# Sharing the fp32r low-part split of the PEER weight units between VectorE and GpSimd

A Trainium2 kernel in raw Bass, reviewed for correctness before it was run.

## The reference

~~~python
import jax, jax.numpy as jnp
from jax import lax
import numpy as np
D_MODEL = 2048
BATCH = 1
SEQ = 512
DEPTH = 1
D_PLE = 256
RMS_EPS = 1e-6
POOL_WINDOWS = (2, 4, 8, 16)
N_POOL_GROUPS = 4
POOL_GROUP_DIM = 128
D_POOL = N_POOL_GROUPS * POOL_GROUP_DIM
N_HEADS = 12
QK_NOPE_DIM = 128
QK_ROPE_DIM = 64
QK_HEAD_DIM = QK_NOPE_DIM + QK_ROPE_DIM
V_HEAD_DIM = 128
Q_LORA_RANK = 512
KV_LORA_RANK = 512
D_ATTN = N_HEADS * V_HEAD_DIM
ROPE_THETA = 10000.0
Q_BLOCK = 128
D_MIX = D_POOL + D_ATTN
D_IN = D_POOL + Q_LORA_RANK + KV_LORA_RANK + QK_ROPE_DIM
PEER_HEADS = 8
PEER_N_KEYS = 128
PEER_N_EXPERTS = PEER_N_KEYS * PEER_N_KEYS
PEER_TOPK = 16
PEER_HALF_DIM = 128
PEER_QUERY_DIM = 2 * PEER_HALF_DIM
PEER_TOKEN_CHUNK = 128
PEER_V_SCALE = 0.5
kernel_name = "hymba_pool_mla_peer_block"
def rmsnorm(x, g):
    xf = x.astype(jnp.float32)
    y = xf * lax.rsqrt(jnp.mean(xf * xf, axis=-1, keepdims=True) + RMS_EPS)
    return (y * g.astype(jnp.float32)).astype(x.dtype)
def rope_tables(positions):
    inv_freq = ROPE_THETA ** (-jnp.arange(0, QK_ROPE_DIM, 2, dtype=jnp.float32) / QK_ROPE_DIM)
    ang = positions.astype(jnp.float32)[..., None] * inv_freq
    return jnp.cos(ang), jnp.sin(ang)
def apply_rope(x, cos, sin):
    half = x.shape[-1] // 2
    x1, x2 = x[..., :half], x[..., half:]
    c = cos.astype(x.dtype)
    s = sin.astype(x.dtype)
    return jnp.concatenate([x1 * c - x2 * s, x2 * c + x1 * s], axis=-1)
def pool_mixer(xp, pool_w, pool_scale):
    b, s, _ = xp.shape
    xg = xp.astype(jnp.float32).reshape(b, s, N_POOL_GROUPS, POOL_GROUP_DIM)
    csum = jnp.cumsum(xg, axis=1)
    t = jnp.arange(s)
    outs = []
    for gi, w in enumerate(POOL_WINDOWS):
        c = csum[:, :, gi]
        lag = jnp.pad(c[:, :s - w], ((0, 0), (w, 0), (0, 0)))
        cnt = jnp.minimum(t + 1, w).astype(jnp.float32)[None, :, None]
        outs.append((c - lag) / cnt - xg[:, :, gi])
    pooled = jnp.stack(outs, axis=2).astype(xp.dtype)
    mixed = jnp.einsum('bsgc,gcd->bsgd', pooled, pool_w).reshape(b, s, D_POOL)
    return mixed * pool_scale
def mla_attention(q_c, kv_c, k_r, q_norm_g, w_uq, kv_norm_g, w_ukv, cos, sin):
    b, s, _ = q_c.shape
    q = (rmsnorm(q_c, q_norm_g) @ w_uq).reshape(b, s, N_HEADS, QK_HEAD_DIM)
    q_nope = q[..., :QK_NOPE_DIM]
    q_rope = apply_rope(q[..., QK_NOPE_DIM:], cos[:, :, None], sin[:, :, None])
    kv = (rmsnorm(kv_c, kv_norm_g) @ w_ukv).reshape(b, s, N_HEADS, QK_NOPE_DIM + V_HEAD_DIM)
    k_nope = kv[..., :QK_NOPE_DIM]
    v = kv[..., QK_NOPE_DIM:]
    k_rope = apply_rope(k_r, cos, sin)
    scale = QK_HEAD_DIM ** -0.5
    outs = []
    for qb in range(s // Q_BLOCK):
        q0 = qb * Q_BLOCK
        kend = q0 + Q_BLOCK
        sc = (jnp.einsum('bqhd,bkhd->bhqk', q_nope[:, q0:kend], k_nope[:, :kend])
              + jnp.einsum('bqhr,bkr->bhqk', q_rope[:, q0:kend], k_rope[:, :kend]))
        sc = sc.astype(jnp.float32) * scale
        causal = jnp.arange(kend)[None, :] <= (q0 + jnp.arange(Q_BLOCK))[:, None]
        sc = jnp.where(causal, sc, jnp.float32(-1e30))
        pr = jax.nn.softmax(sc, axis=-1).astype(v.dtype)
        outs.append(jnp.einsum('bhqk,bkhd->bqhd', pr, v[:, :kend]))
    o = jnp.concatenate(outs, axis=1)
    return o.reshape(b, s, D_ATTN)
def peer_ffn(xn, wq, sub_keys, u, v):
    b, s, d = xn.shape
    t = b * s
    xt = xn.reshape(t, d)
    q = (xt @ wq).reshape(t, PEER_HEADS, 2, PEER_HALF_DIM)
    sc = jnp.einsum('thpc,hpnc->thpn', q, sub_keys).astype(jnp.float32)
    top_v, top_i = lax.top_k(sc, PEER_TOPK)
    kk = PEER_TOPK * PEER_TOPK
    cand_v = (top_v[:, :, 0, :, None] + top_v[:, :, 1, None, :]).reshape(t, PEER_HEADS, kk)
    cand_id = (top_i[:, :, 0, :, None] * PEER_N_KEYS + top_i[:, :, 1, None, :]).reshape(t, PEER_HEADS, kk)
    best_v, best_pos = lax.top_k(cand_v, PEER_TOPK)
    expert = jnp.take_along_axis(cand_id, best_pos, axis=-1)
    gate = jax.nn.softmax(best_v, axis=-1).astype(xn.dtype)
    n_chunks = t // PEER_TOKEN_CHUNK
    def chunk_fn(args):
        xc, ec, gc = args
        hc = jnp.einsum('cd,chkd->chk', xc, u[ec])
        ac = gc * jax.nn.gelu(hc)
        return jnp.einsum('chk,chkd->cd', ac, v[ec])
    out = lax.map(chunk_fn, (
        xt.reshape(n_chunks, PEER_TOKEN_CHUNK, d),
        expert.reshape(n_chunks, PEER_TOKEN_CHUNK, PEER_HEADS, PEER_TOPK),
        gate.reshape(n_chunks, PEER_TOKEN_CHUNK, PEER_HEADS, PEER_TOPK)))
    return out.reshape(b, s, d)
def setup_inputs(seed: int = 0) -> dict:
    key = jax.random.key(seed)
    ks = jax.random.split(key, 24)
    f32 = jnp.float32
    nrm = lambda k, shape, sc: jax.random.normal(k, shape, f32) * sc
    gain = lambda k, shape: 1.0 + 0.02 * jax.random.normal(k, shape, f32)
    L = DEPTH
    return {
        "x": jax.random.normal(ks[0], (BATCH, SEQ, D_MODEL), f32),
        "p": jax.random.normal(ks[1], (DEPTH, BATCH, SEQ, D_PLE), f32),
        "positions": jnp.broadcast_to(jnp.arange(SEQ, dtype=jnp.int32), (BATCH, SEQ)),
        "mix_norm_g": gain(ks[2], (L, D_MODEL)),
        "w_in": nrm(ks[3], (L, D_MODEL, D_IN), D_MODEL ** -0.5),
        "pool_w": nrm(ks[4], (L, N_POOL_GROUPS, POOL_GROUP_DIM, POOL_GROUP_DIM), POOL_GROUP_DIM ** -0.5),
        "pool_scale": gain(ks[5], (L, D_POOL)),
        "q_norm_g": gain(ks[6], (L, Q_LORA_RANK)),
        "w_uq": nrm(ks[7], (L, Q_LORA_RANK, N_HEADS * QK_HEAD_DIM), Q_LORA_RANK ** -0.5),
        "kv_norm_g": gain(ks[8], (L, KV_LORA_RANK)),
        "w_ukv": nrm(ks[9], (L, KV_LORA_RANK, N_HEADS * (QK_NOPE_DIM + V_HEAD_DIM)), KV_LORA_RANK ** -0.5),
        "w_o": nrm(ks[10], (L, D_MIX, D_MODEL), D_MIX ** -0.5),
        "ffn_norm_g": gain(ks[11], (L, D_MODEL)),
        "peer_wq": nrm(ks[12], (L, D_MODEL, PEER_HEADS * PEER_QUERY_DIM), D_MODEL ** -0.5),
        "peer_sub_keys": nrm(ks[13], (L, PEER_HEADS, 2, PEER_N_KEYS, PEER_HALF_DIM), PEER_HALF_DIM ** -0.5),
        "peer_u": nrm(ks[14], (L, PEER_N_EXPERTS, D_MODEL), D_MODEL ** -0.5),
        "peer_v": nrm(ks[15], (L, PEER_N_EXPERTS, D_MODEL), PEER_V_SCALE),
        "ple_norm_g": gain(ks[16], (L, D_MODEL)),
        "ple_w_gate": nrm(ks[17], (L, D_MODEL, D_MODEL), D_MODEL ** -0.5),
        "ple_w_proj": nrm(ks[18], (L, D_PLE, D_MODEL), D_PLE ** -0.5),
        "final_norm_g": gain(ks[19], (D_MODEL,)),
    }
def reference(x, p, positions, mix_norm_g, w_in, pool_w, pool_scale, q_norm_g, w_uq,
              kv_norm_g, w_ukv, w_o, ffn_norm_g, peer_wq, peer_sub_keys, peer_u, peer_v,
              ple_norm_g, ple_w_gate, ple_w_proj, final_norm_g):
    cos, sin = rope_tables(positions)
    h = x
    o1 = D_POOL
    o2 = o1 + Q_LORA_RANK
    o3 = o2 + KV_LORA_RANK
    for i in range(DEPTH):
        z = rmsnorm(h, mix_norm_g[i]) @ w_in[i]
        y_pool = pool_mixer(z[..., :o1], pool_w[i], pool_scale[i])
        y_attn = mla_attention(z[..., o1:o2], z[..., o2:o3], z[..., o3:],
                               q_norm_g[i], w_uq[i], kv_norm_g[i], w_ukv[i], cos, sin)
        h = h + jnp.concatenate([y_pool, y_attn], axis=-1) @ w_o[i]
        h = h + peer_ffn(rmsnorm(h, ffn_norm_g[i]), peer_wq[i], peer_sub_keys[i], peer_u[i], peer_v[i])
        gate = jax.nn.sigmoid(rmsnorm(h, ple_norm_g[i]) @ ple_w_gate[i])
        h = h + gate * (p[i] @ ple_w_proj[i])
    return rmsnorm(h, final_norm_g)
_drawn_inputs = setup_inputs
def setup_inputs(seed=0):
    import zlib
    import numpy as np
    out = dict(_drawn_inputs(seed))
    spreads = {}
    factors = {'pool_scale': 18.488,
     'q_norm_g': 5.738,
     'kv_norm_g': 4.477,
     'ple_norm_g': 64.0,
     'final_norm_g': 8.472,
     'ffn_norm_g': 5.907}
    for name, (base, spread) in spreads.items():
        noise = np.random.default_rng([zlib.crc32(name.encode()), seed]).standard_normal(out[name].shape)
        drawn = base * np.exp(spread * noise) if base else spread * noise
        out[name] = __import__('jax').numpy.asarray(drawn.astype(out[name].dtype))
    for name, factor in factors.items():
        out[name] = (out[name] * factor).astype(out[name].dtype)
    return out
~~~

## The kernel before

This version passed the check below.

Parts that the change does not touch are left out, as marked.

~~~python
from contextlib import ExitStack
import concourse.bass as bass
import numpy as np
from concourse import mybir
F32 = mybir.dt.float32
F32R = mybir.dt.float32r
BF16 = mybir.dt.bfloat16
U32 = mybir.dt.uint32
I32 = mybir.dt.int32
ALU = mybir.AluOpType
ACT = mybir.ActivationFunctionType
AX = mybir.AxisListType
P = 128
T = 512
D = 2048
DC = D // P
TC = T // P
EPS = 1e-6
HEADS = 12
LC = 512 // P
QK = 192
SCALE = QK ** -0.5
WINDOWS = (2, 4, 8, 16)
PH = 8
TOPK = 16
NK = 128
HK = PH * TOPK
D_PLE = 256
U_IN = 0
N_IN = 13
U_HEAD0 = U_IN + N_IN
HEAD_HALF = 6
U_V = U_HEAD0 + 1
N_V = HEADS // 4
U_HEAD = U_V + N_V - 1
U_WO = U_HEAD + HEADS
U_WQ = U_WO + DC
GROUP = 4
N_GROUPS = NK // GROUP
U_ALONE = U_WQ + 2 * PH + 2 * (PH - 1)
ALONE = 3
U_BLOCK = U_ALONE + ALONE
U_PEER = U_WQ + 2 * PH + N_GROUPS
PER_GROUP = 7
N_PEER = PER_GROUP * N_GROUPS
U_PROJ = U_PEER + N_PEER
U_GATE = U_PROJ + 2
C_IDENT, C_IOTA, C_MASK, C_DUP = 0, 128, 256, 384
C_GAIN = 512
G_MIX, G_FFN, G_PLE, G_FIN, G_Q, G_KV, G_POOL = (C_GAIN + o for o in (0, 16, 32, 48, 64, 68, 72))
N_GAIN = 76
TB = 32
N_TB = T // TB
OH = 8
def build_block(nc, x_t, p_t, positions, gains, consts, rope_cols, pool_inv, w_in, pool_w, w_head, w_v,
                w_o, w_q, keys, u_t, v, w_proj, w_gate, out_t):
    ctx = ExitStack()
    with ctx:
        base = (nc.sbuf_base + 63) // 64 * 64
        h_dram = nc.dram_tensor("spilled_scores", (N_GROUPS, P, T), F32, kind="Internal").ap()
        g_dram = nc.dram_tensor("gate_matrix", (N_TB, P, NK, TB), F32, kind="Internal").ap()
        def at(name, offset, shape, dtype=F32):
            return nc.alloc_sbuf_tensor_at(name, shape, dtype, offset=base + offset)
        K = 1024
        raw = [at(f"raw{s}", 4 * K * s, [P, 8, P]) for s in range(2)]
        w_hi = [at(f"w_hi{s}", (8 + 8 * s) * K, [P, 16, P], F32R) for s in range(2)]
        w_lo = [at(f"w_lo{s}", (24 + 8 * s) * K, [P, 16, P], F32R) for s in range(2)]
        h_at, one, two, rest = 40 * K, 72 * K, 136 * K, 200 * K
        h = at("h", h_at, [P, DC, T])
# ... lines 70 to 150 left out
        bank = [ctx.enter_context(nc.psum_tensor(f"bank{i}", [P, T], F32)) for i in range(8)]
        def sem(name):
            return ctx.enter_context(nc.semaphore(name))
        raw_loaded = [sem(f"raw_loaded{s}") for s in range(2)]
        hi_ready = sem("hi_ready")
        lo_ready = sem("lo_ready")
        weights_used = sem("weights_used")
        const_in = sem("const_in")
# ... lines 159 to 235 left out
        PER_TOPK = 20
        ROPE_STEPS = 11
        ACC = DC + 1
# ... lines 239 to 242 left out
        def chunk(tensor, n):
            if isinstance(n, int):
                return tensor[:, n, :]
            return tensor[:, bass.ds(n, 1), :].rearrange("p a t -> p (a t)")
        def peer_unit(g, k):
            return g * PER_GROUP + U_PEER + 1 + k
        def peer_slot(k, par):
            return (U_PEER + 1 + k + par) % 2
        def spilled(n):
            return n * GROUP + GROUP - 1
        block = ctx.enter_context(nc.Block())
        @block.sync
        def _(sp):
            def load_unit(u, halves, parts=(0, 1)):
                for s in parts:
                    if not isinstance(u, int) or u > 0:
                        sp.wait_ge(lo_ready, 2 * u - 1 + s)
                    dst, src = halves(s)
                    sp.dma_start(dst, src).then_inc(raw_loaded[s], 16)
            def packed(w, n):
                return lambda s: (raw[s][:, :, :], w[n, :, 8 * s:8 * s + 8, :])
            def v_part(g, quarter):
                vr = v.rearrange("(g m e) (q c) -> g q e m c", g=N_GROUPS, m=GROUP, q=4)
                return lambda s: (raw[s][:, :, :].rearrange("p (m c) e -> p m (c e)", m=2),
                                  vr[g, quarter, :, 2 * s:2 * s + 2, :])
            sp.dma_start(gain[:, :], gains).then_inc(small_in, 16)
# ... lines 269 to 282 left out
            def head_w(n):
                return lambda s: (raw[s][:, 0:HEAD_HALF, :], w_head[n, :, HEAD_HALF * s:HEAD_HALF * (s + 1), :])
            load_unit(U_HEAD0, head_w(0))
            for n in range(N_V):
# ... lines 287 to 308 left out
            with sp.Fori(0, N_TB // 2 - 2) as b2:
                for s in range(2):
                    load_unit(2 * b2 + s + U_BLOCK + 2, packed(u_t, spilled(2 * b2 + s + 2 * PH + 3)))
                    store_block(2 * b2 + s, s)
            load_unit(U_PEER - 1, packed(u_t, spilled(N_GROUPS - 1)))
            store_block(N_TB - 4, 0)
            for n in range(3):
                load_unit(U_PEER + n, packed(u_t, n))
                store_block(N_TB - 3 + n, (n + 1) % 2)
            for s in range(2):
# ... lines 319 to 325 left out
            def peer_group(g, par, first=False, last=False):
                if not first:
                    for m in range(1, GROUP - 1):
                        load_unit(peer_unit(g, m - 1), packed(u_t, g * GROUP + m))
                if first:
                    load_unit(peer_unit(g, 2), packed(u_t, (g + 1) * GROUP))
                    load_g(g + 1, 1 - par)
                elif not last:
                    sp.wait_ge(e_gated, GROUP * g)
                    load_g(g + 1, 1 - par)
                    load_unit(peer_unit(g, 2), packed(u_t, (g + 1) * GROUP))
                for q in range(4):
                    load_unit(peer_unit(g, 3 + q - (1 if last else 0)), v_part(g, q))
            load_g(0, 0)
            peer_group(0, 0, first=True)
# ... lines 341 to 347 left out
            for n in range(2):
                load_unit(U_PROJ + n, packed(w_proj, n))
            with sp.Fori(0, DC) as n:
                load_unit(n + U_GATE, packed(w_gate, n))
# ... lines 352 to 356 left out
        def _(pe):
            def passes(out, blk, slot, m_hi, m_lo, first, last):
                pe.matmul(out, w_hi[slot][:, blk, :], m_hi, start=first, stop=False)
                pe.matmul(out, w_hi[slot][:, blk, :], m_lo, start=False, stop=False)
                return pe.matmul(out, w_lo[slot][:, blk, :], m_hi, start=False, stop=last)
            def half_in(u, s):
                pe.wait_ge(lo_ready, 2 * u + 1 + s)
            def unit(u, slot, out, x_hi, x_lo, before=None, quarter_done=None):
                for b in range(16):
# ... lines 366 to 460 left out
            def values(n):
                slot = (U_V + n) % 2
                for t in range(TC):
# ... lines 464 to 469 left out
                    for c in range(LC):
                        if t == 0 and c % 2 == 0:
                            half_in(U_V + n, c // 2)
                        hi_c = w_hi[slot][:, 4 * c:4 * c + 4, :].rearrange("p h d -> p (h d)")
                        lo_c = w_lo[slot][:, 4 * c:4 * c + 4, :].rearrange("p h d -> p (h d)")
                        pe.matmul(out, l_hi[1][:, c, ts], hi_c, start=(c == 0), stop=False)
                        pe.matmul(out, l_hi[1][:, c, ts], lo_c, start=False, stop=False)
# ... lines 477 to 571 left out
            g_block(N_TB - 2, 0)
            unit(U_PEER, U_PEER % 2, bank[0], x2_hi, x2_lo, quarter_done=groups(N_TB - 1))
            def first_product(u, slot, b, scaled):
                if scaled is not None:
# ... lines 576 to 590 left out
            def peer_group(g, par, first=False, last=False):
                for k, scaled in enumerate((g * GROUP, g * GROUP + 1, g * GROUP + 2)[:2 if last else 3]):
                    first_product(peer_unit(g, k), peer_slot(k, par), (1 + k + par) % 2,
                                  scaled=None if first and k == 0 else scaled)
                for q in range(4):
                    k = 3 + q - (1 if last else 0)
                    second_product(g, par, q, peer_unit(g, k), peer_slot(k, par), first)
            peer_group(0, 0, first=True)
            peer_group(1, 1)
# ... lines 600 to 605 left out
            for n in range(DC):
                u, b = U_PROJ + n // 8, n % 8 * 2
                if n % 4 == 0:
                    half_in(u, n // 4 % 2)
# ... lines 610 to 630 left out
        def _(act):
            def hi(u, slot, halves=(0, 1), n=8):
                for s in halves:
                    act.wait_ge(raw_loaded[s], 16 * u + 16)
                    if s == 0 and not (isinstance(u, int) and u < 2):
                        act.wait_ge(weights_used, u - 1)
                    act.activation(w_hi[slot][:, 8 * s:8 * s + n, :], raw[s][:, 0:n, :], ACT.Copy)\
                       .then_inc(hi_ready, 1)
            def alone():
                act.wait_ge(small_in, 16)
# ... lines 641 to 644 left out
            for i in range(4):
                if i < 2:
                    hi(0, 0, halves=(i,))
                act.wait_ge(x_in[i], 16)
                for c in range(4 * i, 4 * i + 4):
# ... lines 650 to 796 left out
            def g_block(b, s, last=False):
                g_evict(b, s, 0)
                hi(b + U_BLOCK + 1, (U_BLOCK + 1 + s) % 2, halves=(0,))
                g_evict(b, s, 1)
                hi(b + U_BLOCK + 1, (U_BLOCK + 1 + s) % 2, halves=(1,))
                g_evict(b, s, 2)
                if not last:
# ... lines 804 to 830 left out
            def peer_group(g, par, first=False, last=False):
                p = g * GROUP + 1
                if first:
                    hi(peer_unit(g, 1), peer_slot(1, par))
                    gelu(0)
                    hi(peer_unit(g, 2), peer_slot(2, par))
                    gated_hi(0, a_slot(0, par))
                    activate(p, a_slot(1, par))
                else:
                    hi(peer_unit(g, 1), peer_slot(1, par))
                    activate(p, a_slot(1, par))
                    hi(peer_unit(g, 2), peer_slot(2, par))
                activate(p + 1, a_slot(3, par))
                activate(p + 2, a_slot(2, par))
                if not last:
                    hi(peer_unit(g, 3), peer_slot(3, par))
                    activate(p + 3, a_slot(0, 1 - par))
                for q in range(4):
                    k = 4 + q - (1 if last else 0)
                    hi(peer_unit(g, k), peer_slot(k, par))
                    if last:
                        for c in range(4 * q, 4 * q + 4):
# ... lines 853 to 864 left out
            peer_group(N_GROUPS - 1, 1, last=True)
            hi(U_PROJ + 1, (U_PROJ + 1) % 2)
            for n in range(0, DC, 2):
                if n == 8:
# ... lines 869 to 891 left out
        def _(dve):
            def lo(u, slot, halves=(0, 1), n=8):
                for s in halves:
                    dve.wait_ge(hi_ready, 2 * u + s + 1)
                    dve.tensor_tensor(w_lo[slot][:, 8 * s:8 * s + n, :], raw[s][:, 0:n, :],
                                      w_hi[slot][:, 8 * s:8 * s + n, :].bitcast(F32), ALU.subtract)\
                       .then_inc(lo_ready, 1)
            def inverse(k, buf, n):
                dve.wait_ge(stat_sum, k + 1)
# ... lines 901 to 905 left out
            for c in range(DC):
                if c % 4 == 0 and c < 8:
                    lo(0, 0, halves=(c // 4,))
                dve.wait_ge(x1_hi_ready, c + 1)
                dve.scalar_tensor_tensor(x1_lo[:, c, :], h[:, c, :], gain[:, c:c + 1],
                                         x1_hi[:, c, :].bitcast(F32), ALU.mult, ALU.subtract).then_inc(x1_ready, 1)
            lo(1, 1)
            dve.wait_ge(const_in, 16 * 8)
# ... lines 914 to 940 left out
            def latent(i):
# ... lines 942 to 946 left out
                for c in range(LC):
                    dve.wait_ge(lat_hi, 4 * i + c + 1)
                    dve.tensor_tensor(l_lo[i][:, c, :], z[:, 4 * i + c, :], l_hi[i][:, c, :].bitcast(F32),
                                      ALU.subtract).then_inc(lat_ready, 1)
            in_evict(0, 0)
            with dve.Fori(0, 2) as i:
# ... lines 953 to 990 left out
            def head_mixed(hd, n):
                dve.wait_ge(y_hi, hd + 1)
                dve.tensor_tensor(chunk(x1_lo, n), bank[6][:, :], chunk(x1_hi, n).bitcast(F32), ALU.subtract)\
                   .then_inc(y_ready, 1)
            def head_softmax(hd):
# ... lines 996 to 1011 left out
            for g in range(4):
                dve.wait_ge(pool_hi, g + 1)
                dve.scalar_tensor_tensor(x1_lo[:, g, :], bank[6 + g % 2][:, :],
                                         gain[:, G_POOL - C_GAIN + g:G_POOL - C_GAIN + g + 1],
                                         x1_hi[:, g, :].bitcast(F32), ALU.mult, ALU.subtract).then_inc(y_ready, 1)
            lo(U_HEAD + 1, (U_HEAD + 1) % 2, n=HEAD_HALF)
            values_out(N_V - 1)
# ... lines 1019 to 1041 left out
            with dve.Fori(0, DC // 2) as i:
                for k in range(2):
# ... lines 1044 to 1048 left out
                    dve.scalar_tensor_tensor(chunk(x2_lo, n), chunk(h, n), gain[:, bass.ds(n + G_FFN - C_GAIN, 1)],
                                             chunk(x2_hi, n).bitcast(F32), ALU.mult, ALU.subtract)\
                       .then_inc(x2_ready, 1)
                    acc_add(0, n, 2 + k, h_sq)
# ... lines 1053 to 1068 left out
            LOWEST = -3.0e38
# ... lines 1070 to 1072 left out
                step(ins, max_next=True)
                for t in range(TC):
                    dve.max_index(index[:, t, 0:8], values[:, t, 0:8], src[:, t, 0:n])
                    ins = dve.match_replace(cut[:, t, 0:n], values[:, t, 0:8], src[:, t, 0:n], LOWEST)
                step(ins, max_next=True)
                for t in range(TC):
                    ins = dve.max(values[:, t, 8:16], cut[:, t, 0:n])
                step(ins, max_next=True)
                for t in range(TC):
                    ins = dve.max_index(index[:, t, 8:16], values[:, t, 8:16], cut[:, t, 0:n])
                step(ins)
            def half_topk(step, n, p):
                before_max(s_ready, n + 1)
                top16(step, t_v[p], t_i[p], s_f[p], s_cut, NK)
                step(dve.tensor_copy(t_if[p][:, :, :], t_i[p][:, :, :]))
            def best_pairs(step):
                step(dve.tensor_tensor(cand[:, :, :, :],
                                       t_v[0][:, :, :].unsqueeze(3).to_broadcast([P, TC, TOPK, TOPK]),
                                       t_v[1][:, :, :].unsqueeze(2).to_broadcast([P, TC, TOPK, TOPK]), ALU.add),
                     max_next=True)
                top16(step, b_v, b_pos, cand[:, :, :, :].rearrange("p t a b -> p t (a b)"), cand_cut, TOPK * TOPK)
            def keys_and_gates(step, hd):
                dve.tensor_tensor(b_exp[:, :, :], b_v[:, :, :], b_v[:, :, 0:1].to_broadcast([P, TC, TOPK]),
                                  ALU.subtract).then_inc(gate_in, 1)
                flat = b_pos[:, :, :].rearrange("p t k -> p (t k)")
                dve.tensor_scalar(pos_hl[0][:, :], flat, 4, None, ALU.logical_shift_right)
                step(dve.tensor_scalar(pos_hl[1][:, :], flat, 15, None, ALU.bitwise_and))
                for p in range(2):
                    dve.tensor_tensor(pick[p][:, :, :], pos_hl[p][:, :].unsqueeze(2).to_broadcast([P, TC * TOPK, TOPK]),
                                      iota[:, None, 0:TOPK].to_broadcast([P, TC * TOPK, TOPK]), ALU.is_equal)\
                       .then_inc(pick_ready, 1)
                dve.wait_ge(gate_exp, hd + 1)
                step(dve.tensor_reduce(b_sum[:, :], b_exp[:, :, :], AX.X, ALU.add))
                step(dve.reciprocal(b_inv[:, :], b_sum[:, :]))
                def chosen(i):
                    if isinstance(hd, int):
                        return sel[i][:, :, hd, :]
                    return sel[i][:, :, bass.ds(hd, 1), :].rearrange("p t a k -> p t (a k)")
                step(dve.tensor_tensor(chosen(2), b_exp[:, :, :], b_inv[:, :].unsqueeze(2).to_broadcast([P, TC, TOPK]),
                                       ALU.mult))
                dve.wait_ge(picked_ready, 2 * hd + 2)
                for p in range(2):
                    ins = dve.tensor_reduce(chosen(p), picked[p][:, :, :].rearrange("p (t k) m -> p t k m", t=TC),
                                            AX.X, ALU.add)
                step(ins)
            lo(U_WQ + 1, (U_WQ + 1) % 2)
            inverse(3, rinv, D)
            query_out(0, 0, U_WQ)
            lo(U_WQ + 2, U_WQ % 2)
            query_out(1, 1, U_WQ + 1)
            with dve.Fori(1, PH) as i:
                u = 4 * i + U_WQ - 2
                step, k = step_by_step(PER_TOPK * (i - 1))
                lo(u + 1, (U_WQ + 1) % 2)
                half_topk(step, 2 * i - 2, 0)
                query_out(2 * i, 0, u)
                lo(u + 2, U_WQ % 2)
                half_topk(step, 2 * i - 1, 1)
                lo(u + 3, (U_WQ + 1) % 2)
                best_pairs(step)
                query_out(2 * i + 1, 1, u + 2)
                lo(u + 4, U_WQ % 2)
                keys_and_gates(step, i - 1)
                assert k[0] == PER_TOPK
            step, k = step_by_step(PER_TOPK * (PH - 1))
            half_topk(step, 2 * PH - 2, 0)
            half_topk(step, 2 * PH - 1, 1)
            best_pairs(step)
            keys_and_gates(step, PH - 1)
            def one_hots(q, s, first=False):
                o = [P, OH, NK]
                if first and q == 0:
                    dve.wait_ge(lo_ready, 2 * U_BLOCK + 2)
                if not first:
                    dve.wait_ge(oh_g, q - 1)
                dve.tensor_tensor(one_i[s][:, :, :], iota[:, None, :].to_broadcast(o),
                                  hk_t[0][:, bass.ds(OH * q, OH)].unsqueeze(2).to_broadcast(o), ALU.is_equal)\
                   .then_inc(oh_i, 1)
                if not first:
                    dve.wait_ge(g_done, 2 * q - 2)
                dve.tensor_tensor(one_j[s][:, :, :], iota[:, None, :].to_broadcast(o),
                                  hk_t[1][:, bass.ds(OH * q, OH)].unsqueeze(2).to_broadcast(o), ALU.is_equal)\
                   .then_inc(oh_j, 1)
            dve.wait_ge(hk_ready, 3)
            def g_block(b, s, first=False):
                for e in range(TB // OH):
                    one_hots((TB // OH) * b + e, e % 2, first=first and e < 2)
                    if e in (1, 2):
                        lo(b + U_BLOCK + 1, (U_BLOCK + 1 + s) % 2, halves=(e - 1,))
            g_block(0, 0, first=True)
            g_block(1, 1)
            with dve.Fori(1, N_TB // 2) as b2:
                for s in range(2):
                    g_block(2 * b2 + s, s)
            def scale(j, m, par, n, u=None, b=None):
                if m == GROUP - 1:
                    dve.wait_ge(h_in[par], 16 * n + 16)
                    scores = h_pre[par]
                else:
                    dve.wait_ge(weights_used, u + 1)
                    scores = bank[b]
                dve.tensor_tensor(h_s[:, :], scores[:, :], rinv[:, :], ALU.mult).then_inc(e_scaled, 1)
            def gate(j, m, par, n):
                dve.wait_ge(e_gelu, j + 1)
                dve.wait_ge(g_in[par], 16 * n + 16)
                dve.tensor_tensor(h_a[:, :].rearrange("p (b t) -> p b t", t=TB),
                                  h_g[:, :].rearrange("p (b t) -> p b t", t=TB), g_tile[par][:, :, m, :], ALU.mult)\
                   .then_inc(e_gated, 1)
                a = a_slot(m, par)
                dve.wait_ge(e_hi, j + 1)
                dve.tensor_tensor(a_lo[a][:, :], h_a[:, :], a_hi[a][:, :].bitcast(F32), ALU.subtract)\
                   .then_inc(e_ready, 1)
            def activated(j, m, par, n, u=None, b=None):
                scale(j, m, par, n, u, b)
                gate(j, m, par, n)
            def peer_group(g, g2, par, first=False, last=False):
                p = g * GROUP + 1
                if first:
                    lo(peer_unit(g, 1), peer_slot(1, par))
                    scale(0, 0, par, g2, U_PEER, 0)
                    lo(peer_unit(g, 2), peer_slot(2, par))
                    dve.wait_ge(e_gelu, 1)
                    scale(p, 1, par, g2, peer_unit(g, 0), 1)
                    gate(0, 0, par, g2)
                    dve.wait_ge(e_ready, 1)
                    gate(p, 1, par, g2)
                else:
                    lo(peer_unit(g, 1), peer_slot(1, par))
                    activated(p, 1, par, g2, peer_unit(g, 0), (1 + par) % 2)
                    lo(peer_unit(g, 2), peer_slot(2, par))
                activated(p + 1, 3, par, g2)
                activated(p + 2, 2, par, g2, peer_unit(g, 1), (2 + par) % 2)
                if not last:
                    lo(peer_unit(g, 3), peer_slot(3, par))
                    activated(p + 3, 0, 1 - par, g2 + par, peer_unit(g, 2), (3 + par) % 2)
                for q in range(4):
                    k = 3 + q - (1 if last else 0)
                    lo(peer_unit(g, k + 1), peer_slot(k + 1, par), halves=(0,))
                    for c in range(4):
                        if c < 3:
                            dve.wait_ge(v_done, 12 * g + 3 * q + c + 1)
                        else:
                            dve.wait_ge(weights_used, peer_unit(g, k) + 1)
                        hc = h[:, 4 * q + c, :]
                        dve.tensor_tensor(hc, bank[2 + c][:, :], hc, ALU.add).then_inc(v_added, 1)
                        if c == 0:
                            lo(peer_unit(g, k + 1), peer_slot(k + 1, par), halves=(1,))
                    if last:
                        for c in range(4 * q, 4 * q + 4):
                            third_lo(c)
            def third_lo(c):
                dve.wait_ge(x3_hi_ready, c + 1)
                dve.scalar_tensor_tensor(x2_lo[:, c, :], h[:, c, :],
                                         gain[:, G_PLE - C_GAIN + c:G_PLE - C_GAIN + c + 1],
                                         x2_hi[:, c, :].bitcast(F32), ALU.mult, ALU.subtract).then_inc(x3_ready, 1)
            for s in range(2):
                dve.wait_ge(g_stored[s], 16 * (N_TB // 2))
            acc_clear()
            peer_group(0, 0, 0, first=True)
            for c in range(2):
                dve.wait_ge(p_hi, c + 1)
                dve.tensor_tensor(pt_lo[:, c, :], pt[:, c, :], pt_hi[:, c, :].bitcast(F32), ALU.subtract)\
                   .then_inc(p_ready, 1)
            peer_group(1, 0, 1)
            with dve.Fori(1, N_GROUPS // 2 - 1) as g2:
                peer_group(2 * g2, g2, 0)
                peer_group(2 * g2 + 1, g2, 1)
            peer_group(N_GROUPS - 2, N_GROUPS // 2 - 1, 0)
            peer_group(N_GROUPS - 1, N_GROUPS // 2 - 1, 1, last=True)
            lo(U_PROJ + 1, (U_PROJ + 1) % 2)
            for n in range(1, DC, 2):
                if n == 9:
                    lo(U_GATE, U_GATE % 2)
                if n % 8 == 7:
                    dve.wait_ge(weights_used, U_PROJ + n // 8 + 1)
                else:
                    dve.wait_ge(proj_done, n + 1 - n // 8)
                dve.tensor_copy(proj[:, n, :], bank[n % 4][:, :]).then_inc(dve_proj_out, 1)
            lo(U_GATE + 1, (U_GATE + 1) % 2)
            inverse(4, rinv, D)
            acc_clear()
            def gate_out(n, k, more=True):
                if more:
                    lo(n + U_GATE + 1, (U_GATE + 1 + k) % 2)
                dve.wait_ge(weights_used, n + U_GATE + 1)
                dve.tensor_tensor(g_pre[:, :], bank[k][:, :], rinv[:, :], ALU.mult).then_inc(gate_pre, 1)
                dve.wait_ge(gate_sig, n + 1)
                dve.tensor_tensor(g_mul[:, :], g_sig[:, :], chunk(proj, n), ALU.mult).then_inc(gate_mul, 1)
                dve.wait_ge(gate_mul, n + 1)
                dve.tensor_tensor(chunk(h, n), chunk(h, n), g_mul[:, :], ALU.add).then_inc(h_end, 1)
                acc_add(2, n, 2 + k, end_sq)
            gate_out(0, 0, more=False)
            with dve.Fori(0, (DC - 2) // 2) as i:
                gate_out(2 * i + 1, 1)
                gate_out(2 * i + 2, 0)
            gate_out(DC - 1, 1, more=False)
            inverse(5, rinv, D)
            for c in range(DC):
                dve.scalar_tensor_tensor(proj[:, c, :], h[:, c, :],
                                         gain[:, G_FIN - C_GAIN + c:G_FIN - C_GAIN + c + 1], rinv[:, :],
                                         ALU.mult, ALU.mult).then_inc(fin_ready, 1)
        @block.gpsimd
        def _(pool):
            for c in range(1, DC):
                pool.wait_ge(sq_ready, c + 1)
                if c > 1:
                    pool.wait_ge(pool_step, c - 1)
                pool.tensor_tensor(x_acc[:, :], sq_x[:, 0, :] if c == 1 else x_acc[:, :], sq_x[:, c, :], ALU.add)\
                    .then_inc(pool_step, 1)
            steps = [0]
            def win_do(ins):
                steps[0] += 1
                ins.then_inc(win_step, 1)
                pool.wait_ge(win_step, steps[0])
            for g, w in enumerate(WINDOWS):
                if g:
                    pool.wait_ge(pooled, g)
                pool.wait_ge(in_out, 10 + g)
                src, i = z[:, 9 + g, :], 0
                for e in range(g + 1):
                    s = 2 ** e
                    win_do(pool.tensor_tensor(win[i][:, s:T], src[:, s:T], src[:, 0:T - s], ALU.add))
                    win_do(pool.tensor_copy(win[i][:, 0:s], src[:, 0:s]))
                    src, i = win[i][:, :], 1 - i
                win_do(pool.tensor_scalar(win[i][:, w:T], src[:, w:T], 1.0 / w, None, ALU.mult))
                win_do(pool.tensor_tensor(win[i][:, 0:w], src[:, 0:w], p_inv[:, g, 0:w], ALU.mult))
                pool.tensor_tensor(z[:, 9 + g, :], win[i][:, :], z[:, 9 + g, :], ALU.subtract).then_inc(pooled, 1)
            def copy_v(hd, k):
                pool.tensor_copy(v_h[k][:, :, :].rearrange("p c d -> p (c d)"), chunk(v_all, hd + 4))\
                    .then_inc(v_copied, 1)
            pool.wait_ge(v_out, 4 * N_V)
            copy_v(0, 0)
            copy_v(1, 1)
            with pool.Fori(1, HEADS // 2) as i:
                for k in range(2):
                    pool.wait_ge(mixed, 2 * i + k - 1)
                    copy_v(2 * i + k, k)
            def keys(hd):
                for p in range(2):
                    pool.wait_ge(pick_ready, 2 * hd + p + 1)
                    pool.tensor_tensor(
                        picked[p][:, :, :].rearrange("p (t k) m -> p t k m", t=TC),
                        pick[p][:, :, :].rearrange("p (t k) m -> p t k m", t=TC),
                        t_if[p][:, :, :].unsqueeze(2).to_broadcast([P, TC, TOPK, TOPK]), ALU.mult)\
                        .then_inc(picked_ready, 1)
            with pool.Fori(0, PH - 1) as hd:
                keys(hd)
            for u in range(U_ALONE + 1, U_ALONE + ALONE + 1):
                for s in range(2):
                    pool.wait_ge(hi_ready, 2 * u + s + 1)
                    pool.wait_ge(lo_ready, 2 * u + s)
                    pool.tensor_tensor(w_lo[u % 2][:, 8 * s:8 * s + 8, :], raw[s][:, :, :],
                                       w_hi[u % 2][:, 8 * s:8 * s + 8, :].bitcast(F32), ALU.subtract)\
                        .then_inc(lo_ready, 1)
            keys(PH - 1)
            def gated(q, s, first=False):
                pool.wait_ge(oh_i, q + 1)
                if not first:
                    pool.wait_ge(g_done, 2 * q - 2)
                pool.tensor_tensor(one_g[s][:, :, :], one_i[s][:, :, :],
                                   hk_t[2][:, bass.ds(OH * q, OH)].unsqueeze(2).to_broadcast([P, OH, NK]), ALU.mult)\
                    .then_inc(oh_g, 1)
            gated(0, 0, first=True)
            gated(1, 1, first=True)
            with pool.Fori(1, T // OH // 2) as q2:
                for s in range(2):
                    gated(2 * q2 + s, s)
            for c in range(DC):
                pool.wait_ge(h3_sq, c + 1)
                pool.wait_ge(acc_step, ACC + c + 1)
                pool.tensor_tensor(acc[:, :], acc[:, :], sq_h[c % 2][:, :], ALU.add).then_inc(acc_step, 1)
def _units(w, rows, cols):
    return np.ascontiguousarray(w.reshape(rows, P, cols, P).transpose(2, 1, 0, 3))
def _columns(g):
    return np.asarray(g).reshape(-1, P).T
def _constants():
    c = np.zeros((P, 4 * P), np.float32)
    r = np.arange(P)
    c[:, C_IDENT:C_IDENT + P] = np.eye(P)
    c[:, C_IOTA:C_IOTA + P] = r
    c[:, C_MASK:C_MASK + P] = np.where(r[None, :] <= r[:, None], 0.0, -1e30)
    c[:, C_DUP:C_DUP + P] = (r[:, None] % 64 == r[None, :] % 64)
    return c
def _rope_columns():
    freq = np.float32(10000.0) ** (-np.arange(0, 64, 2, dtype=np.float32) / np.float32(64))
    phase = np.repeat(np.array([np.pi / 2, np.pi / 2, np.pi, 0.0]), 32)
    return np.stack([np.tile(freq, 4), phase], 1).astype(np.float32)
def _pool_inverse():
    t = np.arange(16)
    return np.broadcast_to(np.stack([1.0 / np.minimum(t + 1, w) for w in WINDOWS])[None], (P, 4, 16)).astype(np.float32)
def kernel(x, p, positions, mix_norm_g, w_in, pool_w, pool_scale, q_norm_g, w_uq, kv_norm_g, w_ukv, w_o,
           ffn_norm_g, peer_wq, peer_sub_keys, peer_u, peer_v, ple_norm_g, ple_w_gate, ple_w_proj, final_norm_g):
    import concourse.bacc as bacc
    from concourse.bass_utils import run_bass_kernel_spmd
    a = np.asarray
    turn = np.r_[0:32, 32:64, 32:64, 0:32]
    w = a(w_in)[0]
    w = np.concatenate([w[:, 512:1536], w[:, 1536:1600][:, turn], w[:, 0:512]], 1)
    uq = a(w_uq)[0].reshape(LC, P, HEADS, QK)
    ukv = a(w_ukv)[0].reshape(LC, P, HEADS, 2 * P)
    head = np.concatenate([uq[..., :P], uq[..., P:][..., turn], ukv[..., :P]], 0)
    arrays = {
        "x_t": a(x)[0].T.reshape(DC, P, T).transpose(1, 0, 2),
        "p_t": a(p)[0, 0].T.reshape(2, P, T).transpose(1, 0, 2),
        "positions": a(positions),
        "gains": np.concatenate([_columns(g) for g in (mix_norm_g, ffn_norm_g, ple_norm_g, final_norm_g, q_norm_g,
                                                       kv_norm_g, pool_scale)], 1),
        "consts": _constants(),
        "rope_cols": _rope_columns(),
        "pool_inv": _pool_inverse(),
        "w_in": _units(w, DC, N_IN),
        "pool_w": a(pool_w)[0].transpose(1, 0, 2),
        "w_head": head.transpose(2, 1, 0, 3),
        "w_v": ukv[..., P:].reshape(LC, P, N_V, 4, P).transpose(2, 1, 0, 3, 4).reshape(N_V, P, 16, P),
        "w_o": _units(a(w_o)[0], DC, DC),
        "w_q": _units(a(peer_wq)[0], DC, DC),
        "keys": a(peer_sub_keys)[0].reshape(2 * PH, NK, P).transpose(2, 0, 1),
        "u_t": a(peer_u)[0].reshape(NK, NK, DC, P).transpose(0, 3, 2, 1),
        "v": a(peer_v)[0],
        "w_proj": a(ple_w_proj)[0].reshape(2, P, 2, 8, P).transpose(2, 1, 3, 0, 4).reshape(2, P, 16, P),
        "w_gate": _units(a(ple_w_gate)[0], DC, DC),
    }
    arrays = {n: np.ascontiguousarray(v) for n, v in arrays.items()}
    nc = bacc.Bacc("TRN2", target_bir_lowering=False, num_devices=1)
    aps = {n: nc.dram_tensor(f"in_{n}", v.shape, mybir.dt.from_np(v.dtype), kind="ExternalInput").ap()
           for n, v in arrays.items()}
    out = nc.dram_tensor("out_t", (P, DC, T), F32, kind="ExternalOutput").ap()
    build_block(nc, **aps, out_t=out)
    got = run_bass_kernel_spmd(nc, [{f"in_{n}": v for n, v in arrays.items()}], core_ids=[0])
    return got.results[0]["out_t"].transpose(2, 1, 0).reshape(1, T, D)
~~~

## The change

In the PEER phase VectorE produces both halves of every `w_lo` unit while it also scales scores, gates activations and adds expert outputs into `h`. The change leaves VectorE only half 0 of each unit and moves half 1 to GpSimd, which has little to do after the gate-matrix blocks. Both engines count on `lo_ready` in strict alternation, so the loader and TensorE keep their existing waits. VectorE takes over both halves again from `U_PROJ + 1`.

~~~diff
--- before.py
+++ after.py
@@ -1184,40 +1184,41 @@
                    .then_inc(e_ready, 1)
             def activated(j, m, par, n, u=None, b=None):
                 scale(j, m, par, n, u, b)
                 gate(j, m, par, n)
+            def lo_first(u, slot):
+                dve.wait_ge(lo_ready, 2 * u)
+                lo(u, slot, halves=(0,))
             def peer_group(g, g2, par, first=False, last=False):
                 p = g * GROUP + 1
                 if first:
-                    lo(peer_unit(g, 1), peer_slot(1, par))
+                    lo_first(peer_unit(g, 1), peer_slot(1, par))
                     scale(0, 0, par, g2, U_PEER, 0)
-                    lo(peer_unit(g, 2), peer_slot(2, par))
+                    lo_first(peer_unit(g, 2), peer_slot(2, par))
                     dve.wait_ge(e_gelu, 1)
                     scale(p, 1, par, g2, peer_unit(g, 0), 1)
                     gate(0, 0, par, g2)
                     dve.wait_ge(e_ready, 1)
                     gate(p, 1, par, g2)
                 else:
-                    lo(peer_unit(g, 1), peer_slot(1, par))
+                    lo_first(peer_unit(g, 1), peer_slot(1, par))
                     activated(p, 1, par, g2, peer_unit(g, 0), (1 + par) % 2)
-                    lo(peer_unit(g, 2), peer_slot(2, par))
+                    lo_first(peer_unit(g, 2), peer_slot(2, par))
                 activated(p + 1, 3, par, g2)
                 activated(p + 2, 2, par, g2, peer_unit(g, 1), (2 + par) % 2)
                 if not last:
-                    lo(peer_unit(g, 3), peer_slot(3, par))
+                    lo_first(peer_unit(g, 3), peer_slot(3, par))
                     activated(p + 3, 0, 1 - par, g2 + par, peer_unit(g, 2), (3 + par) % 2)
                 for q in range(4):
                     k = 3 + q - (1 if last else 0)
-                    lo(peer_unit(g, k + 1), peer_slot(k + 1, par), halves=(0,))
+                    lo_first(peer_unit(g, k + 1), peer_slot(k + 1, par))
                     for c in range(4):
                         if c < 3:
                             dve.wait_ge(v_done, 12 * g + 3 * q + c + 1)
                         else:
                             dve.wait_ge(weights_used, peer_unit(g, k) + 1)
                         hc = h[:, 4 * q + c, :]
                         dve.tensor_tensor(hc, bank[2 + c][:, :], hc, ALU.add).then_inc(v_added, 1)
-                        if c == 0:
-                            lo(peer_unit(g, k + 1), peer_slot(k + 1, par), halves=(1,))
                     if last:
                         for c in range(4 * q, 4 * q + 4):
                             third_lo(c)
             def third_lo(c):
@@ -1238,8 +1239,9 @@
                 peer_group(2 * g2, g2, 0)
                 peer_group(2 * g2 + 1, g2, 1)
             peer_group(N_GROUPS - 2, N_GROUPS // 2 - 1, 0)
             peer_group(N_GROUPS - 1, N_GROUPS // 2 - 1, 1, last=True)
+            dve.wait_ge(lo_ready, 2 * U_PROJ + 2)
             lo(U_PROJ + 1, (U_PROJ + 1) % 2)
             for n in range(1, DC, 2):
                 if n == 9:
                     lo(U_GATE, U_GATE % 2)
@@ -1336,8 +1338,18 @@
             gated(1, 1, first=True)
             with pool.Fori(1, T // OH // 2) as q2:
                 for s in range(2):
                     gated(2 * q2 + s, s)
+            def second_lo(u, slot):
+                pool.wait_ge(hi_ready, 2 * u + 2)
+                pool.wait_ge(lo_ready, 2 * u + 1)
+                pool.tensor_tensor(w_lo[slot][:, 8:16, :], raw[1][:, :, :], w_hi[slot][:, 8:16, :].bitcast(F32),
+                                   ALU.subtract).then_inc(lo_ready, 1)
+            pool.wait_ge(lo_ready, 2 * U_PEER + 4)
+            with pool.Fori(0, (N_PEER - 2) // 2) as i:
+                for k in range(2):
+                    second_lo(2 * i + k + U_PEER + 2, (U_PEER + k) % 2)
+            second_lo(U_PROJ, U_PROJ % 2)
             for c in range(DC):
                 pool.wait_ge(h3_sq, c + 1)
                 pool.wait_ge(acc_step, ACC + c + 1)
                 pool.tensor_tensor(acc[:, :], acc[:, :], sq_h[c % 2][:, :], ALU.add).then_inc(acc_step, 1)
~~~

## The check

The check is the build for the chip, then a run in the instruction-level simulator with its race detector on. The run must end, and the outputs must be finite and agree with the reference within bounds. The ways it can end:

A. it passes
B. a data race: two accesses to the same memory (SBUF, PSUM or DRAM) that nothing orders, a PSUM bank conflict among them
C. a semaphore race: a wait that different increments can meet, or an increment or clear that is not ordered with a wait and can change what the wait sees
D. deadlock or hang: instructions wait on each other for ever, whether the build finds the cycle, the simulator stops, or the run times out
E. NaN or inf turns up in an output or on the way
F. wrong values: finite, but they differ from the reference by more than the check allows
G. a read of memory that was never written or still holds another tile's data, or an access out of bounds
H. the build refuses the kernel: no space, an operand or instruction that the hardware rules do not allow, or a check of the builder such as low-precision accumulation
I. the chip stops the program with an error

## The review, before the run

**Unit ranges.** The constants give `U_PEER` = 92, `U_PROJ` = 92 + 224 = 316 and `peer_unit(g, k)` = 7g + 93 + k.
- VectorE's `lo_first` covers 94 to 100 in group 0, seven units in each later group, and 311 to 316 in the last group (k + 1 = 3..6 gives 313..316).
- GpSimd's loop runs 111 trips of two, which is units 94 to 315. `second_lo(U_PROJ, ...)` then adds 316. The two sets match.

**Slots.** `peer_slot(k, par)` equals u % 2 because 7g has the parity of g. GpSimd's `(U_PEER + k) % 2` for unit 2i + k + 94 is also u % 2. Safe.

**`lo_ready` counts.** The last `g_block` splits unit 93 and leaves the count at 188. GpSimd's entry wait `2 * U_PEER + 4` is 188.
- `lo_first(u)` waits for 2u and raises it to 2u + 1. `second_lo(u)` waits for 2u + 1 and raises it to 2u + 2.
- Only one engine can supply each value, so no threshold can be met by the wrong increment.
- The hand-back `dve.wait_ge(lo_ready, 2 * U_PROJ + 2)` orders `lo(U_PROJ + 1)` after GpSimd's last half.

**Buffers.**
- `raw[1]`: the loader waits for `2 * u - 1 + s`, which for s = 1 is GpSimd's increment for unit u - 1.
- `w_lo[slot][:, 8:16]`: GpSimd waits for `hi_ready` 2u + 2. ScalarE reaches that only after `act.wait_ge(weights_used, u - 1)`, so TensorE has finished unit u - 2.
- `w_hi`: read only after `hi_ready`, and rewritten only after TensorE used the unit, which itself needed `lo_ready`. Safe.
- All operands are SBUF, so GpSimd's lack of PSUM access does not matter. The subtraction is the fp32 form already used for the `ALONE` units. Values should not change.

**Middle groups.** VectorE's added wait for 2u replaces work that stood earlier in its own stream. GpSimd needs only `hi_ready` and VectorE's half 0, so groups 0 to 30 add no cycle.

**Last group, the least trusted place.** GpSimd is not free for the whole PEER phase. Its final loop does `pool.wait_ge(h3_sq, c + 1)` and adds `sq_h[c % 2]` into `acc`. That loop now sits behind every `second_lo`, including `U_PROJ`.

The squares must come from ScalarE, since VectorE's visible code in this phase never increments `h3_sq`. ScalarE's last group runs `hi(peer_unit(g, k), ...)` and then `for c in range(4 * q, 4 * q + 4):`, whose body is left out. It must contain the high part that raises `x3_hi_ready`, because `third_lo` waits on it per chunk. The square of the same chunk most likely sits there too.

`sq_h` has two buffers. The square for c = 2 must therefore wait until GpSimd has added c = 0. `acc_step` is `ACC` + 1 = 18 after the clear and 19 after that add.

If the squares are there, the order is:
1. ScalarE does `hi` for 313, squares c = 0 and 1, then waits at c = 2 for `acc_step` 19.
2. GpSimd finishes `second_lo(313)` and waits in `second_lo(314)` for `hi_ready` 2·314 + 2 = 630.
3. ScalarE issues `hi` for 314 only at q = 1, after c = 3.

Each then waits for the other. VectorE stops behind them: `third_lo(2)` or `third_lo(3)` lacks `x3_hi_ready`, or `lo_first(314)` lacks `hi_ready`. Before the change GpSimd was already in the `acc` loop, so the adds freed the buffers.

The escape is that the omitted lines put the squares after `hi(U_PROJ)`, for example in the projection loop. Then GpSimd would be in the `acc` loop in time. Double buffering and the per-chunk accumulation on GpSimd argue for squares made chunk by chunk in the last group.

Chances: A 21%, B 3%, C 2%, D 70%, E 1%, F 1%, G 1%, H 1%, I 0%.

Forecast: D.

## The result

The version deadlocked.

~~~text
DeadlockException: Deadlock detected!
simulate(): machine quiescent with 9 timeline(s) still parked — deadlock:
  core 0 I-10233: parked on SemWait { wait: SyncWait { sync_type: semaphore, id: 102, ant_name: Some("hi_ready"), wait_mode: sem_ge_reg, wait_value: None, wait_reg: Some("Pool_tmp_10229") }, receive_overhead_ns: 8 }
  core 0 I-6045: parked on SemWait { wait: SyncWait { sync_type: semaphore, id: 103, ant_name: Some("lo_ready"), wait_mode: sem_ge_imm, wait_value: Some(629), wait_reg: None }, receive_overhead_ns: 12 }
  core 0 I-7828: parked on SemWait { wait: SyncWait { sync_type: semaphore, id: 157, ant_name: Some("acc_step"), wait_mode: sem_ge_imm, wait_value: Some(19), wait_reg: None }, receive_overhead_ns: 8 }
  core 0 I-7830: parked on DeviceAcquire { device: Engine { engine: Activation, component: WAIT_STAGE }, role: OTHER, parts: DeviceParts { mask: 65535, mode: 0 } }
  core 0 I-7832: parked on DeviceAcquire { device: Engine { engine: Activation, component: WAIT_STAGE }, role: OTHER, parts: DeviceParts { mask: 65535, mode: 0 } }
  core 0 I-7834: parked on DeviceAcquire { device: Engine { engine: Activation, component: WAIT_STAGE }, role: OTHER, parts: DeviceParts { mask: 65535, mode: 0 } }
  core 0 I-927: parked on SemWait { wait: SyncWait { sync_type: semaphore, id: 103, ant_name: Some("lo_ready"), wait_mode: sem_ge_imm, wait_value: Some(629), wait_reg: None }, receive_overhead_ns: 0 }
  core 0 I-9779: parked on SemWait { wait: SyncWait { sync_type: semaphore, id: 192, ant_name: Some("x3_hi"), wait_mode: sem_ge_imm, wait_value: Some(4), wait_reg: None }, receive_overhead_ns: 7 }
  core 0 I-9781: parked on DeviceAcquire { device: Engine { engine: DVE, component: WAIT_STAGE }, role: OTHER, parts: DeviceParts { mask: 65535, mode: 0 } }
  Core 0: ACT waits for PL, PL waits for ACT.
  The program has branches, so an instruction said to be still to come may never run.
  Core 0: ACT is stuck at I-7828 (Activation, kernel.py:830): acc_step (Sem157) is 18 and must be >= 19. PL I-10254 (TensorTensor, kernel.py:1355) would add 1, but comes 10 instructions after I-10233, where PL is stuck; 20 more instructions would add to it.
  Core 0: PL is stuck at I-10233 (RegisterAlu, just before kernel.py:1345): hi_ready (Sem102) is 628 and must be >= 630. ACT I-7835 (Activation, kernel.py:637) would add 1, but comes 4 instructions after I-7828, where ACT is stuck; 15 more instructions would add to it.
[cut]
~~~

## The repair

A later version passed the same check. Against the failing version:

~~~diff
--- before.py
+++ after.py
@@ -1339,23 +1339,25 @@
             with pool.Fori(1, T // OH // 2) as q2:
                 for s in range(2):
                     gated(2 * q2 + s, s)
             def second_lo(u, slot):
                 pool.wait_ge(hi_ready, 2 * u + 2)
                 pool.wait_ge(lo_ready, 2 * u + 1)
                 pool.tensor_tensor(w_lo[slot][:, 8:16, :], raw[1][:, :, :], w_hi[slot][:, 8:16, :].bitcast(F32),
                                    ALU.subtract).then_inc(lo_ready, 1)
             pool.wait_ge(lo_ready, 2 * U_PEER + 4)
-            with pool.Fori(0, (N_PEER - 2) // 2) as i:
+            with pool.Fori(0, (N_PEER - 6) // 2) as i:
                 for k in range(2):
                     second_lo(2 * i + k + U_PEER + 2, (U_PEER + k) % 2)
-            second_lo(U_PROJ, U_PROJ % 2)
+            second_lo(U_PROJ - 4, U_PROJ % 2)
             for c in range(DC):
+                if c % 4 == 0:
+                    second_lo(U_PROJ - 3 + c // 4, (U_PROJ + 1 + c // 4) % 2)
                 pool.wait_ge(h3_sq, c + 1)
                 pool.wait_ge(acc_step, ACC + c + 1)
                 pool.tensor_tensor(acc[:, :], acc[:, :], sq_h[c % 2][:, :], ALU.add).then_inc(acc_step, 1)
 def _units(w, rows, cols):
     return np.ascontiguousarray(w.reshape(rows, P, cols, P).transpose(2, 1, 0, 3))
 def _columns(g):
     return np.asarray(g).reshape(-1, P).T
 def _constants():
     c = np.zeros((P, 4 * P), np.float32)
~~~

## Why

**The fault.** GpSimd has two duties in the last PEER group, and the change puts them in an order that ScalarE's program cannot meet. The lines are

`with pool.Fori(0, (N_PEER - 2) // 2) as i:` and `second_lo(U_PROJ, U_PROJ % 2)`, both ahead of `for c in range(DC):`.

All second halves up to unit 316 (`U_PROJ`) therefore come before the first addition of `sq_h[c % 2]` into `acc`.

**Code order on each engine, last group (g = 31).** `peer_unit(31, k)` is 310 + k.
- ScalarE: for each q, `hi(peer_unit(g, k), peer_slot(k, par))` with k = 3 + q, then `for c in range(4 * q, 4 * q + 4):`. That gives `hi` for 313, chunks 0 to 3, `hi` for 314, chunks 4 to 7, and so on to 316.
- GpSimd: `second_lo` for 313, 314, 315, 316, then the additions for c = 0 to 15.

**The cycle.**
1. ScalarE finished `hi` for 313, so `hi_ready` is 2·313 + 2 = 628, the value the tool prints.
2. GpSimd went on to unit 314 and needs 2·314 + 2 = 630. Unit 314 is 2i + k + 94 with i = 110 and k = 0, the last trip of its `Fori`. The tool prints "hi_ready (Sem102) is 628 and must be >= 630".
3. ScalarE stands at kernel.py:830, where "acc_step (Sem157) is 18 and must be >= 19". With `ACC` = 17, 18 is what GpSimd's c = 0 addition waits for, and 19 is what that addition makes. Its supplier, kernel.py:1355, is the `acc` addition, "10 instructions after I-10233, where PL is stuck".
4. The supplier of `hi_ready`, the `hi` activation at kernel.py:637, "comes 4 instructions after I-7828, where ACT is stuck".

ScalarE waits for GpSimd's later code, and GpSimd for ScalarE's later code. The rest follow. The `x3_hi` wait for 4 matches `third_lo(3)` on VectorE, which stands before `lo_first` for 314. The two waits for `lo_ready` 629 match TensorE's `half_in(314, 0)` and the loader's first half of unit 315. Both need that `lo_first`.

**The repair.** It restores an order that matches ScalarE's.
- `(N_PEER - 6) // 2` is 109 trips, units 94 to 311.
- `second_lo(U_PROJ - 4, U_PROJ % 2)` does 312, slot 0.
- `if c % 4 == 0:` with `second_lo(U_PROJ - 3 + c // 4, ...)` does 313, 314, 315 and 316 at c = 0, 4, 8 and 12. Slots 1, 0, 1, 0 equal u % 2.

GpSimd now adds chunks 0 to 3 before it asks for `hi` of 314, so the `sq_h` buffers come free and ScalarE reaches that `hi`. Every repaired line belongs to this reordering. It is a cure: the same units, thresholds and additions remain, only their order changes, and the later version passed. The handshake between `lo_first` and `second_lo` is untouched and was not at fault.

**Not settled.** Line 830 is left out. That it is the square of chunk 2 waiting for buffer 0 is inferred from the threshold 19 and `sq_h[c % 2]`. The engines of I-6045 and I-927 are inferred from the threshold arithmetic.

## On a chip

Yes, a chip should hang the same way, though no chip run is shown. The cycle lies in the program order of two engines and in semaphore thresholds, so no timing avoids it; the Trainium skill's PSUM page calls the ScalarE and GpSimd queues strict FIFO. Its page on debugging hangs lists an unsatisfiable set of semaphore waits as a cause of a hang, which the runtime would report as `NRT_TIMEOUT` or as status 1204.

## The review in hindsight

The review was right, in letter and in cause. The deciding step was to read past the new `second_lo` code to GpSimd's older duty: "That loop now sits behind every `second_lo`, including `U_PROJ`." It then set that loop against ScalarE's q loop and computed both thresholds, `acc_step` 19 and `hi_ready` 630. The tool prints both in its account of the cycle between ScalarE and GpSimd.

It also named its one uncertain premise, that ScalarE makes the squares chunk by chunk inside the last group, and said where they would have to stand for the version to pass. The lines that decide this are left out, so the remaining 21% on a pass was fair. Its list of followers was right as well: VectorE did stop behind ScalarE, at `third_lo(3)`, one of the three places it offered. Its claim that groups 0 to 30 add no cycle fits the run, which stopped in group 31. No real flaw appears.

## What to carry to other kernels

When work is moved to an engine that looks idle, list everything that engine already does later in its program and which engines wait on it. Write both in-order programs side by side for the last, irregular trips: matching counts and correct slots do not show that two orders are compatible. A two-buffer handshake lets the producer run only two items ahead, so until the consumer has freed the first item it must not wait for anything that the producer issues from its third item on, and likewise for each later item. Where the producer alternates two kinds of work, interleave the consumer's work in the same order.
